# A change to a kernel

A Trainium2 kernel in raw Bass. Each change is traced through the code before it is run; then its result is given, and at the end why.

## The inputs

From the reference program:

~~~python
D_MODEL = 1024
BATCH = 1
SEQ = 512
DEPTH = 1
MIX_WIDTH = D_MODEL
DIFF_WIDTH = MIX_WIDTH // 2
RET_WIDTH = MIX_WIDTH - DIFF_WIDTH
N_DIFF_HEADS = 4
DIFF_V_DIM = DIFF_WIDTH // N_DIFF_HEADS
DIFF_QK_DIM = DIFF_V_DIM // 2
N_RET_HEADS = 4
RET_V_DIM = RET_WIDTH // N_RET_HEADS
RET_QK_DIM = RET_V_DIM // 2
DIFF_QK_COLS = N_DIFF_HEADS * 2 * DIFF_QK_DIM
RET_QK_COLS = N_RET_HEADS * RET_QK_DIM
SPLIT_SIZES = (DIFF_QK_COLS, DIFF_QK_COLS, DIFF_WIDTH, RET_QK_COLS, RET_QK_COLS, RET_WIDTH, RET_WIDTH)
SPLIT_POINTS = (512, 1024, 1536, 1792, 2048, 2560)
IN_COLS = 3072
ROPE_THETA = 500000.0
ROPE_FRACTION = 4
RET_THETA = 10000.0
Q_BLOCK = 128
RET_CHUNK = 128
N_KEYS = 128
N_EXPERTS = N_KEYS * N_KEYS
PEER_HEADS = 8
PEER_TOPK = 16
PEER_KEY_DIM = 256
PEER_TOKEN_BLOCK = 128
EPS = 1e-6
RWKV_HEAD = 64
D_RWKV = D_MODEL // 2
N_RWKV_HEADS = D_RWKV // RWKV_HEAD
DECAY_LORA = 64
AAA_LORA = 64
GATE_LORA = 160
LN_X_EPS = 64e-5
D_CONV = D_MODEL // 2
CONV_WIDTH = 3
def setup_inputs(seed=0):
    out = dict(first_inputs(seed))
    for name, value in second_inputs(seed + 1).items():
        if name != "x":
            out[name + "_2"] = value
    return out
def setup_inputs(seed=0):
    import zlib
    import numpy as np
    out = dict(_drawn_inputs(seed))
    spreads = {}
    factors = {'diff_lambda': 3.791,
     'ret_norm_g': 2.721,
     'b_gate_2': 8.0,
     'w_lora_w_2': 8.0,
     'a0_2': 5.353,
     'k_k_2': 3.568,
     'k_a_2': 3.192,
     'ln_x_w_2': 4.117,
     'ln_x_b_2': 8.0,
     'norm_xattn_2': 8.0,
     'norm_mem_2': 7.927,
     'norm_mlp_2': 6.406}
    for name, (base, spread) in spreads.items():
        noise = np.random.default_rng([zlib.crc32(name.encode()), seed]).standard_normal(out[name].shape)
        drawn = base * np.exp(spread * noise) if base else spread * noise
        out[name] = __import__('jax').numpy.asarray(drawn.astype(out[name].dtype))
    for name, factor in factors.items():
        out[name] = (out[name] * factor).astype(out[name].dtype)
    return out
~~~

## The kernel

This version passes the check below. Parts that the changes do not touch are left out, as marked.

~~~python
import math
import concourse.bass as bass
from concourse import mybir
from contextlib import ExitStack
F32 = mybir.dt.float32
F32R = mybir.dt.float32r
U32 = mybir.dt.uint32
ALU = mybir.AluOpType
ACT = mybir.ActivationFunctionType
AX = mybir.AxisListType
P = 128
T = 512
# ... lines 13 to 29 left out
PICKS = PEER_HEADS * TOPK
# ... lines 31 to 37 left out
GT = 64
# ... lines 39 to 46 left out
        self.sem = ctx.enter_context(nc.semaphore(name))
# ... lines 48 to 54 left out
        self.orders = orders
# ... lines 56 to 79 left out
    def load(self, sp, k, slot, dram, index, free=True):
# ... lines 81 to 121 left out
    def multiply(self, pe, loop, k, per, out, acts, first=True, last=True, chunks=range(C), tokens=T, before_chunk=None):
# ... lines 123 to 134 left out
def build_program(nc, aps, out_t, stop=99):
# ... lines 136 to 139 left out
    rwkv = {k[5:]: v for k, v in aps.items() if k.startswith("rwkv_")}
# ... lines 141 to 143 left out
    with ctx:
# ... lines 145 to 148 left out
        def sb(name, shape, dt=F32, c=None):
            name = fresh(name)
            return (c or ctx).enter_context(nc.sbuf_tensor(name, shape, dt))
# ... lines 152 to 159 left out
        psum = ctx.enter_context(nc.psum_tensor("psum", [P, 8, T], F32))
# ... lines 161 to 293 left out
        def linear(n, acts, evacuate, engine, tokens=T, prologue=False, norm=None, parts=None, more=(), before=None, then=None, along=None):
# ... lines 295 to 300 left out
            def bank(k):
# ... lines 302 to 407 left out
        def scaled(dst, tokens=T):
# ... lines 409 to 545 left out
        with ExitStack() as local, nc.Block() as block:
# ... lines 547 to 663 left out
            def _(dve):
# ... lines 665 to 697 left out
                nc.vector.tensor_reduce(small[:, 2:4], lam_v[:, 0::2, :], AX.X, ALU.add).then_inc(lam_step.sem, 1)
# ... lines 699 to 701 left out
                nc.vector.tensor_scalar(neg_lam, neg_lam, -LAMBDA_INIT, None, ALU.add).then_inc(lam_step.sem, 1)
# ... lines 703 to 707 left out
                for it in range(steps):
# ... lines 709 to 717 left out
                    nc.vector.scalar_tensor_tensor(amap[:, it % 2, :], probs[:, it % 2, 1, :], stats[:, it, 7:8], probs[:, it % 2, 0, :],
                                                   ALU.mult, ALU.add).then_inc(combined.sem, 1)
# ... lines 720 to 728 left out
        with ExitStack() as local, nc.Block() as block:
# ... lines 730 to 778 left out
            def _(act):
                for j in range(HEADS):
                    act.wait_ge(v_turned.sem, TURNS + j + 1)
                    nc.scalar.activation(v_tok[:, j, :], psum[:, 4 + j, :], ACT.Copy).then_inc(v_copied.sem, 1)
# ... lines 783 to 797 left out
                for j in range(HEADS):
                    act.wait_ge(gn_out.sem, gn_out.at(j + 1))
                    nc.scalar.activation(mix_hi[:, j, :], diff_out[:, j, :], ACT.Copy, scale=gain_d).then_inc(split_hi_ready.sem, 1)
# ... lines 801 to 807 left out
            def _(dve):
                def log_decay(h):
                    nc.vector.tensor_scalar(decay[:, h, :], dist[:, 0, :], lgf[:, h:h + 1], None, ALU.mult).then_inc(arg0_ready.sem, 1)
                    dve.wait_ge(arg0_ready.sem, h + 1)
                    nc.vector.scalar_tensor_tensor(decay[:, h, :], dist[:, 1, :], lgf[:, HEADS + h:HEADS + h + 1], decay[:, h, :],
                                                   ALU.mult, ALU.add).then_inc(arg_ready.sem, 1)
# ... lines 814 to 816 left out
                for j, n in enumerate(ret_rotary):
                    dve.wait_ge(rope_cos.sem, ROPES + j + 1)
                    dve.wait_ge(rope_sin.sem, ROPES + j + 1)
                    nc.vector.tensor_tensor(proj[:, n, :], by_cos[:, j, :], by_sin[:, j, :], ALU.add).then_inc(rope_done.sem, 1)
# ... lines 821 to 870 left out
        class Ups:
# ... lines 872 to 880 left out
            def product(self, pe, k):
                self.free_bank(pe, None, k, None)
                weights.multiply(pe, None, k, None, psum[:, self.bank + k % 2, :], (act_hi, act_lo)).then_inc(weights.unit_done.sem, 1)
            def copy(self, act, loop, k, per):
# ... lines 885 to 887 left out
                nc.scalar.activation(self.buffer[:, k % 2, :], psum[:, self.bank + k % 2, :], ACT.Copy).then_inc(up_copied.sem, 1)
# ... lines 889 to 902 left out
        with peer_local, nc.Block() as block:
# ... lines 904 to 913 left out
            place = sb("best_places", [P, PICKS], U32, local)
# ... lines 915 to 951 left out
            def _(act):
                def copy_scores(tile):
# ... lines 954 to 956 left out
                    nc.scalar.activation(scores_sb[:, tile % 2, :, :], psum[:, 0:4, :].rearrange("p b (l n) -> p (b l) n", n=P),
                                         ACT.Copy).then_inc(list_copied.sem, 1)
# ... lines 959 to 965 left out
                for tile in range(TT):
# ... lines 967 to 973 left out
                    nc.scalar.activation(picks_t[:, :, tile * P:(tile + 1) * P], psum[:, 4, 0:3 * P].rearrange("p (r t) -> p r t", r=3),
                                         ACT.Copy).then_inc(picks_copied.sem, 1)
# ... lines 976 to 988 left out
            def _(dve):
                dve.wait_ge(keys_loaded.sem, 32)
                for tile in range(TT):
# ... lines 992 to 1009 left out
                    nc.vector.tensor_tensor(pairs, top_s[:, 0::2, :].unsqueeze(3).to_broadcast([P, PEER_HEADS, TOPK, TOPK]),
                                            top_s[:, 1::2, :].unsqueeze(2).to_broadcast([P, PEER_HEADS, TOPK, TOPK]), ALU.add).then_inc(top.sem, 1)
# ... lines 1012 to 1017 left out
                    for h in range(PEER_HEADS):
                        nc.vector.max_index(place[:, h * TOPK:h * TOPK + 8], best[:, h, 0:8], cand[:, h, :]).then_inc(top.sem, 1)
# ... lines 1020 to 1022 left out
                    for h in range(PEER_HEADS):
                        dve.wait_ge(top.sem, n1 + 1 + 3 * PEER_HEADS + h + 1)
                        nc.vector.max_index(place[:, h * TOPK + 8:(h + 1) * TOPK], best[:, h, 8:16], cand_rest[:, h, :]).then_inc(top.sem, 1)
# ... lines 1026 to 1029 left out
                    nc.vector.tensor_tensor(gates, best[:, :, :], best[:, :, 0:1].to_broadcast([P, PEER_HEADS, TOPK]), ALU.subtract).then_inc(choose.sem, 1)
                    dve.wait_ge(top.sem, n0 + TOP_STEPS)
                    nc.vector.tensor_scalar(place_a[:], place[:], 4, None, ALU.logical_shift_right).then_inc(choose.sem, 1)
                    nc.vector.tensor_scalar(place_b[:], place[:], TOPK - 1, None, ALU.bitwise_and).then_inc(choose.sem, 1)
# ... lines 1034 to 1038 left out
                    for side, one_hots in ((1, first_j), (0, choose)):
                        nc.vector.tensor_tensor(hot[:, side, :, :], iota[:, 0:TOPK].unsqueeze(1).to_broadcast([P, PICKS, TOPK]),
                                                places[:, side, :].unsqueeze(2).to_broadcast([P, PICKS, TOPK]), ALU.is_equal).then_inc(one_hots.sem, 1)
# ... lines 1042 to 1044 left out
                    nc.vector.tensor_reduce(picks[:, 0, :], hot[:, 0, :, :], AX.X, ALU.add).then_inc(choose.sem, 1)
                    dve.wait_ge(second.sem, tile + 1)
                    nc.vector.tensor_reduce(picks[:, 1, :], hot[:, 1, :, :], AX.X, ALU.add).then_inc(choose.sem, 1)
                    dve.wait_ge(gate_exp.sem, tile + 1)
                    nc.vector.tensor_reduce(gate_sum[:, 0, :], gates, AX.X, ALU.add).then_inc(choose.sem, 1)
# ... lines 1050 to 1052 left out
                    nc.vector.tensor_tensor(gates, gates, gate_sum[:, 1, :].unsqueeze(2).to_broadcast([P, PEER_HEADS, TOPK]), ALU.mult).then_inc(choose.sem, 1)
# ... lines 1054 to 1065 left out
        GSTEPS = GT // QUAD
# ... lines 1067 to 1071 left out
        with ExitStack() as local, nc.Block() as block:
# ... lines 1073 to 1134 left out
            def _(act):
                act.sem_inc(gates_stored[0].sem, 16)
                act.sem_inc(gates_stored[1].sem, 16)
                with act.Fori(0, T // LOOP_TOKENS) as i:
                    for u in range(LOOP_UNITS):
                        half = u * C // GSTEPS
                        if u * C % GSTEPS == 0:
                            act.wait_ge(gates_stored[half].sem, i * 16 + 16)
                        weights.hi_step(act, i, u + weights.AHEAD, LOOP_UNITS)
                        for c in range(C):
                            n = u * C + c
                            act.wait_ge(dense_ready.sem, i * LOOP_STEPS + (n + HOTS + 1))
                            nc.scalar.activation(stage[:, half, :, n % GSTEPS * QUAD:(n % GSTEPS + 1) * QUAD],
                                                 psum[:, c % 2, :].rearrange("p (t j) -> p j t", t=QUAD), ACT.Copy).then_inc(dense_copied.sem, 1)
# ... lines 1149 to 1153 left out
            def _(sp):
                load_ups(sp, 0)
                dram, index = weights.source(weights.u0)
                with sp.Fori(0, T // LOOP_TOKENS) as i:
                    for u in range(LOOP_UNITS):
                        weights.load(sp, i * LOOP_UNITS + (u + RING), (weights.u0 + u) % RING, dram, i * LOOP_UNITS + (index + u + RING))
                        ups.store(sp, i, u, LOOP_UNITS)
                        if (u + 1) * C % GSTEPS == 0:
                            half = u * C // GSTEPS
                            sp.wait_ge(dense_copied.sem, i * LOOP_STEPS + ((u + 1) * C + 2))
                            sp.dma_start(gates_dram[i * 2 + half], stage[:, half, :, :].rearrange("p j t -> p (j t)")).then_inc(gates_stored[half].sem, 16)
# ... lines 1165 to 1167 left out
                for half in range(2):
                    sp.wait_ge(gates_stored[half].sem, 16 * (GBLOCKS // 2 + 1))
# ... lines 1170 to 1178 left out
        def feed_forward(groups, acts, function, gates, h_hi, h_lo, raw_act, raw_gated, gate_tile=None, first_group=0):
# ... lines 1180 to 1184 left out
            with nc.Block() as block:
# ... lines 1186 to 1202 left out
                def _(pe):
                    if first:
                        pe.sem_inc(read.sem, RING)
                    with pe.Fori(0, groups) as i:
# ... lines 1207 to 1209 left out
                        for d in range(C):
                            pe.wait_ge(out_free.sem, i * C + (base + d + 1))
                            bank = psum[:, 4 + d % RING, :]
# ... lines 1213 to 1220 left out
                def _(act):
                    def body(i, last):
                        for k in range(per):
# ... lines 1224 to 1227 left out
                            if k < C:
# ... lines 1229 to 1231 left out
                                nc.scalar.activation(h_hi[:, k, :], raw_gated[:, k % 2, :], ACT.Copy).then_inc(ffn_hi.sem, 1)
# ... lines 1233 to 1243 left out
                def _(dve):
                    def body(i, last):
                        for k in range(per):
# ... lines 1247 to 1254 left out
                            if k < C:
# ... lines 1256 to 1259 left out
                                one = raw_act[:, k % 2, :]
                                out = raw_gated[:, k % 2, :]
                                if gates:
                                    one, out = (a.rearrange("p (b t) -> p b t", t=GT) for a in (one, out))
                                nc.vector.tensor_tensor(out, one, other, ALU.mult).then_inc(gated.sem, 1)
# ... lines 1265 to 1269 left out
                            else:
                                d = k - C
                                dve.wait_ge(w.unit_done.sem, i * per + w.done(k))
                                nc.vector.tensor_tensor(x[:, d, :], x[:, d, :], psum[:, 4 + d % RING, :], ALU.add).then_inc(out_free.sem, 1)
# ... lines 1274 to 1285 left out
        def stored_groups(local):
# ... lines 1287 to 1290 left out
            with nc.Block() as block:
# ... lines 1292 to 1336 left out
                def _(act):
# ... lines 1338 to 1340 left out
                    def inner(i, c):
# ... lines 1342 to 1346 left out
                        nc.scalar.activation(inner_hi[:, c, :], group[:, c, :], ACT.Copy).then_inc(ffn_hi.sem, 1)
# ... lines 1348 to 1367 left out
                def _(dve):
# ... lines 1369 to 1378 left out
                    def add(i, d):
                        dve.wait_ge(w.unit_done.sem, w.done(last_group[d]) if i is None else i * C + w.done(first + d))
                        nc.vector.tensor_tensor(x[:, d, :], x[:, d, :], psum[:, 4 + d % RING, :], ALU.add).then_inc(out_free.sem, 1)
# ... lines 1382 to 1441 left out
        def load_rwkv(sp):
            for dst, src in ((vecs[:, 0:40], rwkv["vectors"]), (block_ones[:], rwkv["block_ones"]), (block_avg[:], rwkv["block_average"]),
                             (lora[:, 0, :], rwkv["lora_wa"]), (lora[:, 1, :], rwkv["lora_g"][0:P, :]),
                             (lora[0:32, 2, :], rwkv["lora_g"][P:P + 32, :]), (w0_row[:, :], rwkv["w0"]), (sum_masks[:, :, :], rwkv["sum_masks"])):
                sp.dma_start(dst, src).then_inc(rwkv_loaded.sem, 16)
# ... lines 1447 to 1450 left out
        with ExitStack() as local:
# ... lines 1452 to 1461 left out
            def shift(n):
                nc.vector.wait_ge(shift_diff.sem, n + 2)
                nc.vector.scalar_tensor_tensor(R(n), diff[:, n % 2, :], mu[:, n:n + 1], R(n), ALU.mult, ALU.add).then_inc(shifted.sem, 1)
# ... lines 1465 to 1489 left out
        with ExitStack() as local, nc.Block() as block:
# ... lines 1491 to 1505 left out
            def _(pe):
# ... lines 1507 to 1514 left out
                def lora_products(first):
                    for tile in range(first, first + 2):
                        tokens, j = slice(1 + tile * P, 1 + (tile + 1) * P), tile
# ... lines 1518 to 1532 left out
                def decay_sums(j):
                    for pair in range(2):
# ... lines 1535 to 1538 left out
                            pe.wait_ge(scalar_read.sem, count(scalar_reads, "sums", n - 4))
                        for half in range(2):
                            tile = 2 * pair + half
                            mm = nc.tensor.matmul(psum[:, n % 4, half * 2 * P:(half + 1) * 2 * P], decay_in[:, tile, j * P:(j + 1) * P],
# ... lines 1543 to 1573 left out
            def _(act):
# ... lines 1575 to 1590 left out
                def decays(j):
                    for pair in range(2):
# ... lines 1593 to 1597 left out
                        span = slice(2 * pair * P, 2 * (pair + 1) * P)
                        def two(buf):
                            return buf[:, j % 2, span].rearrange("p (h t) -> p h t", h=2)
                        nc.scalar.activation(two(till), sums[:, :, 0, :], ACT.Exp, scale=-KAPPA)
                        nc.scalar.activation(two(back), sums[:, :, 0, :], ACT.Exp, scale=KAPPA)
                        nc.scalar.activation(two(before), sums[:, :, 1, :], ACT.Exp, scale=-KAPPA)
# ... lines 1604 to 1630 left out
            def _(dve):
# ... lines 1632 to 1636 left out
                def k_steps(first):
# ... lines 1638 to 1641 left out
                    for j in pair:
                        dve.wait_ge(vector_step.sem, count(vector_steps, "factor", j))
                        nc.vector.scalar_tensor_tensor(R(K_ + j), factor[:, j % 2, :], 1.0, R(K_ + j), ALU.add, ALU.mult).then_inc(vector_step.sem, 1)
# ... lines 1645 to 1659 left out
                    dve.wait_ge(scalar_read.sem, count(scalar_reads, "sums", 2 * j + 1))
# ... lines 1661 to 1672 left out
                def convolve(j):
# ... lines 1674 to 1676 left out
                    for behind, tap in ((1, 1), (2, 0)):
                        dve.wait_ge(conv_acc.sem, 3 * j + behind)
                        nc.vector.scalar_tensor_tensor(conv_out[:, j, behind:T], u[:, 0:T - behind], taps[:, j, tap:tap + 1], conv_out[:, j, behind:T],
                                                       ALU.mult, ALU.add).then_inc(conv_acc.sem, 1)
# ... lines 1681 to 1733 left out
        LEVELS = 6
        HALVES = 2 * LEVELS
        pair_mm, pair_done = sig("pair_products_ready"), sig("pair_products_masked")
        inverse_first, inverse_t_first = sig("first_inverse_ready"), sig("first_inverse_t_ready")
        part_ready, times_l, prod_copied = sig("joining_blocks_ready"), sig("l_times_inverse_ready"), sig("l_times_inverse_copied")
        joined, inverse_stepped, stepped = sig("joined_blocks_ready"), sig("inverse_stepped"), sig("inverse_t_stepped")
        unit_added = sig("inverse_t_first_step")
        x0_mm, x0_copied, sa_mm, sa_copied = sig("x0_ready"), sig("x0_copied"), sig("sa_ready"), sig("sa_copied")
        y_mm, y_copied, state_mm, state_done, state_step = sig("y_ready"), sig("y_copied"), sig("state_product_ready"), sig("state_updated"), sig("state_step")
        chunk_masks_loaded = sig("chunk_masks_loaded")
        INVERSE, LOWER, LAK, LRB, LRK = range(5)
        pair_order = [(0, n) for n in range(5)]
        for c in range(TT):
            if c + 1 < TT:
                pair_order += [(c + 1, INVERSE), (c + 1, LOWER)]
            if c:
                pair_order += [(c, LAK), (c, LRB), (c, LRK)]
# ... lines 1751 to 1760 stand in the diff
            x0 = sb("chunk_x0", [P, 8, 64], F32, local)
            sa = sb("chunk_sa", [P, 8, 64], F32, local)
            def at_head(h):
                return (h % 2) * 4 + h // 2
            def rows(h):
                return slice(64 * (h % 2), 64 * (h % 2) + 64)
            def both(b):
                return psum[:, b:b + 2, :].rearrange("p b (h t) -> p (b h) t", t=P)
            def half(buf, g):
# ... lines 1770 to 1789 stand in the diff
                    mm.then_inc(pair_mm.sem, 1)
                def turn_vk(c, b):
                    for n, get in enumerate((lambda j: R(V_ + j), lambda j: R(K_ + j))):
                        for j in range(4):
                            mm = nc.tensor.transpose(psum[:, b + n, j * P:(j + 1) * P], get(j)[:, c * P:(c + 1) * P], ident[:])
                    mm.then_inc(tok_turned.sem, 1)
                def turn_b(c, b):
                    for j in range(4):
                        mm = nc.tensor.transpose(psum[:, b, j * P:(j + 1) * P], bb[:, j, c * P:(c + 1) * P], ident[:])
                    mm.then_inc(tok_turned.sem, 1)
# ... lines 1800 to 1814 stand in the diff
                    for g in range(2):
                        n = c * HALVES + 2 * l + g
                        pe.wait_ge(prod_copied.sem, n + 1)
                        if n >= 2:
                            pe.wait_ge(stepped.sem, n - 1)
# ... lines 1820 to 1831 stand in the diff
                        return psum[:, h % 2, (h // 2) * 64:(h // 2 + 1) * 64]
                    if c:
                        for h in range(8):
                            nc.tensor.matmul(out(h), a_(h, c), state[rows(h), h // 2, :], start=h < 2, stop=False)
                    for h in range(8):
                        mm = nc.tensor.matmul(out(h), lak[:, at_head(h), :], v_t[:, h * 64:(h + 1) * 64], start=not c and h < 2, stop=h >= 6)
# ... lines 1838 to 1844 stand in the diff
                    def out(h):
                        return psum[rows(h), h % 2, (h // 2) * P:(h // 2 + 1) * P]
                    if c:
                        for h in range(8):
                            nc.tensor.matmul(out(h), state[rows(h), h // 2, :], r_(h, c), start=h < 2, stop=False)
                    for h in range(8):
                        nc.tensor.matmul(out(h), sa[:, at_head(h), :], lrb[:, at_head(h), :], start=not c and h < 2, stop=False)
                    for h in range(8):
                        mm = nc.tensor.matmul(out(h), v_t[:, h * 64:(h + 1) * 64], lrk[:, at_head(h), :], start=False, stop=h >= 6)
                    mm.then_inc(y_mm.sem, 1)
                def state_products(c):
                    for h in range(8):
                        out = psum[rows(h), 2 + h % 2, (h // 2) * 64:(h // 2 + 1) * 64]
                        nc.tensor.matmul(out, b_t[:, h * 64:(h + 1) * 64], sa[:, at_head(h), :], start=True, stop=False)
                        mm = nc.tensor.matmul(out, k_t[:, h * 64:(h + 1) * 64], v_t[:, h * 64:(h + 1) * 64], start=False, stop=True)
                    mm.then_inc(state_mm.sem, 1)
                def after(c, s):
                    if c:
                        if s == 0:
                            pe.wait_ge(pair_done.sem, pairs_until(c, LOWER) if c == 1 else pairs_until(c - 1, LRK))
# ... lines 1865 to 1868 left out
                        if s == 1:
                            pe.wait_ge(x0_copied.sem, c)
                            pe.wait_ge(stepped.sem, HALVES * c)
# ... lines 1872 to 1877 left out
                    if c + 1 < TT:
                        if s == 4:
                            if c:
                                pe.wait_ge(y_copied.sem, c)
                            else:
                                pe.wait_ge(pair_done.sem, pairs_until(0, LRK))
                            pair(c + 1, INVERSE)
                        if s == 5:
                            if c:
                                pe.wait_ge(state_step.sem, 2 * c - 1)
                            pair(c + 1, LOWER)
                    if 0 < c < TT:
                        if s == 6:
                            if c + 1 < TT:
                                pe.wait_ge(pair_done.sem, pairs_until(c + 1, INVERSE))
# ... lines 1893 to 1895 left out
                        if s == 7:
                            if c + 1 < TT:
                                pe.wait_ge(pair_done.sem, pairs_until(c + 1, LOWER))
# ... lines 1899 to 1901 left out
                        if s == 8:
                            pe.wait_ge(pair_done.sem, pairs_until(c, LAK))
                            pair(c, LRK)
                        if s == 9:
                            pe.wait_ge(pair_done.sem, pairs_until(c, LRB))
                            turn_vk(c, 2)
                        if s == 10:
                            pe.wait_ge(pair_done.sem, pairs_until(c, LRK))
                            turn_b(c, 0)
                pair(0, INVERSE)
                pair(0, LOWER)
                turn_vk(0, 4)
                turn_b(0, 6)
                for n in (LAK, LRB, LRK):
                    pe.wait_ge(pair_done.sem, n - 1)
                    pair(0, n)
                pe.wait_ge(tok_copied.sem, 2)
                for c in range(TT):
                    for l in range(LEVELS):
# ... lines 1921 to 1927 left out
            def _(act):
                def turned(c):
                    b = 2 if c else 4
                    act.wait_ge(tok_turned.sem, 2 * c + 1)
                    nc.scalar.activation(by_token[:, 0:2, :], psum[:, b:b + 2, :], ACT.Copy).then_inc(tok_copied.sem, 1)
                def turned_b(c):
                    act.wait_ge(tok_turned.sem, 2 * c + 2)
                    nc.scalar.activation(b_t, psum[:, 0 if c else 6, :], ACT.Copy).then_inc(tok_copied.sem, 1)
                def after(c, s):
                    if c:
                        if s == 0:
                            act.wait_ge(x0_mm.sem, c)
                            nc.scalar.activation(x0[:, :, :].rearrange("p (g h) v -> p g (h v)", g=2), psum[:, 0:2, 0:256], ACT.Copy).then_inc(x0_copied.sem, 1)
                        if s == 1:
                            act.wait_ge(sa_mm.sem, c)
                            nc.scalar.activation(sa[:, :, :].rearrange("p h v -> p (h v)"), psum[:, 2, :], ACT.Copy).then_inc(sa_copied.sem, 1)
                        if s == 2:
                            act.wait_ge(y_mm.sem, c)
                            for g in range(2):
                                part_rows = slice(64 * g, 64 * g + 64)
                                copied = nc.scalar.activation(y[part_rows, :, (c - 1) * P:c * P], bank4(g)[part_rows, :, :], ACT.Copy)
                            copied.then_inc(y_copied.sem, 1)
                    if 0 < c < TT:
                        if s == 9:
                            turned(c)
                        if s == 10:
                            turned_b(c)
                turned(0)
                turned_b(0)
                for c in range(TT):
# ... lines 1958 to 1988 stand in the diff
            @block.vector
            def _(dve):
# ... lines 1991 to 2001 stand in the diff
                        part_rows = slice(64 * g, 64 * g + 64)
                        new = psum[part_rows, 2 + g, 0:256].rearrange("p (h v) -> p h v", v=64)
                        if c:
                            step = nc.vector.tensor_tensor(state[part_rows, :, :], state[part_rows, :, :], new, ALU.add)
                        else:
                            step = nc.vector.tensor_copy(state[part_rows, :, :], new)
                    step.then_inc(state_step.sem, 1)
                    dve.wait_ge(state_step.sem, 2 * c + 1)
                    nc.vector.tensor_tensor(state[:, :, :], state[:, :, :], mid_decay[:, 1, :, c].unsqueeze(2).to_broadcast([P, 4, 64]),
                                            ALU.mult).then_inc(state_step.sem, 1)
                    dve.wait_ge(state_step.sem, 2 * c + 2)
                    nc.vector.tensor_tensor(state[:, :, :], state[:, :, :], mid_decay[:, 0, :, c + 1].unsqueeze(2).to_broadcast([P, 4, 64]),
                                            ALU.mult).then_inc(state_done.sem, 1)
                def after(c, s):
                    if s == 3 and c:
                        step_state(c - 1)
                    if c + 1 < TT:
                        if s == 4:
                            masked(c + 1, INVERSE)
                        if s == 5:
                            masked(c + 1, LOWER)
                            unit_diagonal(c + 1)
                    if c:
                        if s == 6:
                            masked(c, LAK)
                        if s == 7:
# ... lines 2028 to 2034 stand in the diff
                for n in (LAK, LRB, LRK):
                    masked(0, n)
                for c in range(TT):
                    for l in range(LEVELS):
                        after(c, 2 * l)
# ... lines 2040 to 2047 stand in the diff
            for j in range(4):
                cols = slice(j * P, (j + 1) * P)
                nc.tensor.matmul(psum[:, 4 + j, :], lora[:, 1, cols], R(G_), start=True, stop=False)
                nc.tensor.matmul(psum[:, 4 + j, :], lora[0:32, 2, cols], rw[0:32, G_ + 1, 1:T + 1], start=False, stop=True).then_inc(gate_product.sem, 1)
        def finish_y(dve):
            for j in range(4):
                dve.wait_ge(gn_out.sem, gn_out.at(j + 1))
                nc.vector.tensor_scalar(y[:, j, :], y[:, j, :], lnw[:, j:j + 1], lnb[:, j:j + 1], ALU.mult, ALU.add).then_inc(out_step.sem, 1)
            for j in range(4):
                dve.wait_ge(out_step.sem, j + 1)
                nc.vector.tensor_tensor(y[:, j, :], y[:, j, :], bonus[:, j, :], ALU.add).then_inc(out_step.sem, 1)
# ... lines 2059 to 2080 left out
        with ExitStack() as local, nc.Block() as block:
# ... lines 2082 to 2116 left out
            def _(act):
                for n, (hi, lo, c, part, gain) in enumerate(operands):
                    nc.scalar.activation(hi[:, c, :], part, ACT.Copy, scale=1.0 if gain is None else gain).then_inc(pre_hi.sem, 1)
                act.wait_ge(gate_bias_loaded.sem, 16)
                act.sem_inc(gate_a.sem, 2)
                with act.Fori(0, C // turn) as i:
                    for q in range(turn):
# ... lines 2124 to 2131 left out
                        nc.scalar.activation(inner_hi[:, bass.ds(i * turn + q, 1), :], merged[:, q % 2, :].unsqueeze(1), ACT.Copy).then_inc(merged_hi_ready.sem, 1)
            @block.vector
            def _(dve):
                for n, (hi, lo, c, part, gain) in enumerate(operands):
                    dve.wait_ge(pre_hi.sem, pre_hi.at(n + 1))
                    if gain is None:
                        nc.vector.tensor_tensor(lo[:, c, :], part, hi[:, c, :].bitcast(F32), ALU.subtract).then_inc(pre_lo.sem, 1)
                    else:
                        nc.vector.scalar_tensor_tensor(lo[:, c, :], part, gain, hi[:, c, :].bitcast(F32),
                                                       ALU.mult, ALU.subtract).then_inc(pre_lo.sem, 1)
                with dve.Fori(0, C // turn) as i:
                    for q in range(turn):
# ... lines 2144 to 2152 left out
                        nc.vector.tensor_tensor(merged[:, q % 2, :], gated_b[:, 0, :], gated_b[:, 1, :], ALU.add).then_inc(merged_f.sem, 1)
                        dve.wait_ge(merged_hi_ready.sem, i * turn + (q + 1))
                        nc.vector.tensor_tensor(inner_lo[:, bass.ds(i * turn + q, 1), :], merged[:, q % 2, :].unsqueeze(1),
# ... lines 2156 to 2159 left out
        def add_to_x(loop, k, bank):
            return nc.vector.tensor_tensor(x[:, at(loop, k), :], x[:, at(loop, k), :], bank, ALU.add)
# ... lines 2162 to 2193 left out
        with ExitStack() as local, nc.Block() as block:
# ... lines 2195 to 2239 left out
            def _(act):
                for n in range(2 * MT):
                    act.wait_ge(v_m_turned.sem, n + 1)
                    nc.scalar.activation(v_m[:, n // 2, (n % 2) * T:(n % 2 + 1) * T], psum[:, 4 + n % 2, :], ACT.Copy).then_inc(v_m_copied.sem, 1)
# ... lines 2244 to 2250 left out
                for it in range(XH * TT):
# ... lines 2252 to 2257 left out
                    nc.scalar.activation(pr_t[:, h % 2, :, tile * P:(tile + 1) * P], psum[:, 3, 0:M].rearrange("p (m t) -> p m t", m=MT),
                                         ACT.Copy).then_inc(x_copied.sem, 1)
                    if tile == TT - 1:
                        for e in range(2):
                            act.wait_ge(x_out.sem, 2 * h + e + 1)
                            nc.scalar.activation(out_f[:, 2 * h + e, :], psum[:, 6 + e, :], ACT.Copy).then_inc(x_out_copied.sem, 1)
# ... lines 2264 to 2299 left out
def constants():
# ... lines 2301 to 2303 left out
    def rope(inv, dim, block):
        half = len(inv)
# ... lines 2306 to 2324 left out
    blocks = np.kron(np.eye(2, dtype=f), np.ones((64, 64), f))
# ... lines 2326 to 2397 left out
def kernel(**inputs):
# ... lines 2399 to 2403 left out
    aps = {k: nc.dram_tensor("in_" + k, v.shape, mybir.dt.from_np(v.dtype), kind="ExternalInput").ap() for k, v in arrays.items()}
# ... lines 2405 to 2409 left out
~~~

## The check

Each version is built for the chip and then run in the instruction-level simulator with its race detector on. The run must end, and the outputs must be finite and agree with the reference within bounds. A version can fail by a data race, a semaphore race, a deadlock, NaN or inf, wrong values, a read of memory that it has not written, or a refusal by the build. The simulator fills memory that was never written with NaN and refuses most reads of bytes that still belong to an earlier tile.

## Change 1, to the kernel above

~~~diff
--- before.py
+++ after.py
@@ -1751,10 +1751,13 @@
         def pairs_until(c, n):
             return pair_order.index((c, n)) + 1
         with ExitStack() as local, nc.Block() as block:
-            masks = sb("chunk_masks", [P, 11, P], F32, local)
-            lak, lrb, lrk, prod, part = (sb(n, [P, 8, P], F32, local) for n in (
-                "chunk_lak", "chunk_lrb", "chunk_lrk", "chunk_l_inverse", "chunk_l_part"))
-            lows, invs, invs_t = ([sb(n, [P, 8, P], F32, local) for _ in range(2)] for n in ("chunk_l_t", "chunk_inverse", "chunk_inverse_t"))
+            B = P // 2
+            masks = sb("chunk_masks", [P, 2, P], F32, local)
+            block_masks = sb("block_masks", [P, 11, B], F32, local)
+            lak, lrb, lrk, inv_t_all = (sb(n, [P, 8, P], F32, local) for n in ("chunk_lak", "chunk_lrb", "chunk_lrk", "chunk_inverse_t_all"))
+            prod, part = (sb(n, [P, 8, B], F32, local) for n in ("chunk_l_inverse", "chunk_l_part"))
+            lows, crosses, invs, invs_t = ([sb(n, [P, 8, B], F32, local) for _ in range(2)] for n in (
+                "chunk_l_t", "chunk_l_t_across", "chunk_inverse", "chunk_inverse_t"))
             by_token = sb("rwkv_by_token", [P, 3, T], F32, local)
             v_t, k_t, b_t = by_token[:, 0, :], by_token[:, 1, :], by_token[:, 2, :]
             state = sb("state", [P, 4, 64], F32, local)
@@ -1770,20 +1773,42 @@
                 return buf[:, 4 * g:4 * g + 4, :]
             def bank4(b):
                 return psum[:, b, :].rearrange("p (h t) -> p h t", t=P)
+            def blocks4(b):
+                return psum[:, b, 0:4 * B].rearrange("p (h t) -> p h t", t=B)
+            def blocks8(b):
+                return psum[:, b, :].rearrange("p (h t) -> p h t", t=B)
             def mask(m, n):
                 return masks[:, m, :].unsqueeze(1).to_broadcast([P, n, P])
+            def block_mask(m, n):
+                return block_masks[:, m, :].unsqueeze(1).to_broadcast([P, n, B])
+            def of(b):
+                return slice(b * B, (b + 1) * B)
             def pair_bank(n):
                 return 2 * (n % 2)
             @block.sync
             def _(sp):
-                sp.dma_start(masks[:, :, :], rwkv["chunk_masks"]).then_inc(chunk_masks_loaded.sem, 16)
+                for b in range(2):
+                    sp.dma_start(block_masks[of(b), :, :], rwkv["chunk_masks"][of(b), :, of(b)]).then_inc(chunk_masks_loaded.sem, 16)
+                sp.dma_start(masks[:, :, :], rwkv["chunk_masks"][:, 0:2, :]).then_inc(chunk_masks_loaded.sem, 16)
             @block.tensor
             def _(pe):
                 def a_(h, c): return kk[rows(h), h // 2, c * P:(c + 1) * P]
                 def b_(h, c): return bb[rows(h), h // 2, c * P:(c + 1) * P]
                 def k_(h, c): return rw[rows(h), K_ + h // 2, 1 + c * P:1 + (c + 1) * P]
                 def r_(h, c): return rw[rows(h), R_ + h // 2, 1 + c * P:1 + (c + 1) * P]
+                def blocks_of_pair(c, n):
+                    one, two = ((a_, b_), (b_, a_))[n]
+                    blocks = [(0, 0, 0), (1, 1, 0)] + [(0, 1, 1)] * (n == LOWER)
+                    for h in range(0, 8, 2):
+                        for left, right, bank in blocks:
+                            for e in range(2):
+                                mm = nc.tensor.matmul(psum[of(left), pair_bank(n) + bank, at_head(h + e) * B:(at_head(h + e) + 1) * B],
+                                                      one(h + e, c)[:, of(left)], two(h + e, c)[:, of(right)], start=True, stop=True)
+                    mm.then_inc(pair_mm.sem, 1)
                 def pair(c, n):
+                    if n in (INVERSE, LOWER):
+                        blocks_of_pair(c, n)
+                        return
                     one, two = ((a_, b_), (b_, a_), (k_, a_), (b_, r_), (k_, r_))[n]
                     for h in range(8):
                         mm = nc.tensor.matmul(both(pair_bank(n))[:, at_head(h), :], one(h, c), two(h, c), start=True, stop=True)
@@ -1800,15 +1825,21 @@
                 def times_inverse(c, l):
                     low, inv = lows[c % 2], invs[c % 2]
                     for g in range(2):
-                        n = c * HALVES + 2 * l + g
-                        pe.wait_ge(part_ready.sem, n + 1)
+                        if l < LEVELS - 1:
+                            pe.wait_ge(part_ready.sem, (c * (LEVELS - 1) + l) * 2 + g + 1)
                         if l == 0:
                             pe.wait_ge(inverse_first.sem, c + 1)
                         else:
                             pe.wait_ge(inverse_stepped.sem, (c * (LEVELS - 1) + l - 1) * 2 + g + 1)
                         for h in range(g, 8, 2):
-                            mm = nc.tensor.matmul(psum[:, 4 + g, (h // 2) * P:(h // 2 + 1) * P], part[:, at_head(h), :], inv[:, at_head(h), :],
-                                                  start=True, stop=True)
+                            cols = slice((h // 2) * B, (h // 2 + 1) * B)
+                            if l < LEVELS - 1:
+                                for b in range(2):
+                                    mm = nc.tensor.matmul(psum[of(b), 4 + g, cols], part[of(b), at_head(h), :], inv[of(b), at_head(h), :],
+                                                          start=True, stop=True)
+                            else:
+                                mm = nc.tensor.matmul(psum[of(1), 4 + g, cols], crosses[c % 2][of(0), at_head(h), :], inv[of(0), at_head(h), :],
+                                                      start=True, stop=True)
                         mm.then_inc(times_l.sem, 1)
                 def join(c, l):
                     inv_t = invs_t[c % 2]
@@ -1820,12 +1851,19 @@
                         if l == 0:
                             pe.wait_ge(inverse_t_first.sem, c + 1)
                         for h in range(g, 8, 2):
-                            mm = nc.tensor.matmul(psum[:, 6 + g, (h // 2) * P:(h // 2 + 1) * P], prod[:, at_head(h), :], inv_t[:, at_head(h), :],
-                                                  start=True, stop=True)
+                            cols = slice((h // 2) * B, (h // 2 + 1) * B)
+                            if l < LEVELS - 1:
+                                for b in range(2):
+                                    mm = nc.tensor.matmul(psum[of(b), 6 + g, cols], prod[of(b), at_head(h), :], inv_t[of(b), at_head(h), :],
+                                                          start=True, stop=True)
+                            else:
+                                mm = nc.tensor.matmul(psum[of(0), 6 + g, cols], prod[of(1), at_head(h), :], inv_t[of(1), at_head(h), :],
+                                                      start=True, stop=True)
                         if l < LEVELS - 1:
                             for h in range(g, 8, 2):
-                                mm = nc.tensor.matmul(psum[:, 4 + g, (h // 2) * P:(h // 2 + 1) * P], inv_t[:, at_head(h), :], prod[:, at_head(h), :],
-                                                      start=True, stop=True)
+                                for b in range(2):
+                                    mm = nc.tensor.matmul(psum[of(b), 4 + g, (h // 2) * B:(h // 2 + 1) * B], inv_t[of(b), at_head(h), :],
+                                                          prod[of(b), at_head(h), :], start=True, stop=True)
                         mm.then_inc(joined.sem, 1)
                 def x0_products(c):
                     def out(h):
@@ -1838,7 +1876,7 @@
                     mm.then_inc(x0_mm.sem, 1)
                 def sa_products(c):
                     for h in range(8):
-                        mm = nc.tensor.matmul(psum[:, 2, at_head(h) * 64:(at_head(h) + 1) * 64], invs_t[c % 2][:, at_head(h), :], x0[:, at_head(h), :],
+                        mm = nc.tensor.matmul(psum[:, 2, at_head(h) * 64:(at_head(h) + 1) * 64], inv_t_all[:, at_head(h), :], x0[:, at_head(h), :],
                                               start=True, stop=True)
                     mm.then_inc(sa_mm.sem, 1)
                 def y_products(c):
@@ -1958,31 +1996,37 @@
                     for l in range(LEVELS):
                         for g in range(2):
                             act.wait_ge(times_l.sem, c * HALVES + 2 * l + g + 1)
-                            nc.scalar.activation(half(prod, g), bank4(4 + g), ACT.Copy).then_inc(prod_copied.sem, 1)
+                            made = slice(0, P) if l < LEVELS - 1 else of(1)
+                            nc.scalar.activation(half(prod, g)[made, :, :], blocks4(4 + g)[made, :, :], ACT.Copy).then_inc(prod_copied.sem, 1)
                         after(c, 2 * l)
                         after(c, 2 * l + 1)
+                    act.wait_ge(stepped.sem, c * HALVES + 2 * (LEVELS - 1))
+                    for b in range(2):
+                        nc.scalar.activation(inv_t_all[of(b), :, of(b)], invs_t[c % 2][of(b), :, :], ACT.Copy)
                 for s in range(3):
                     after(TT, s)
             @block.gpsimd
             def _(pool):
                 def first(c):
                     pool.wait_ge(pair_done.sem, pairs_until(c, LOWER))
-                    nc.gpsimd.tensor_tensor(invs_t[c % 2][:, :, :], lows[c % 2][:, :, :], mask(8, 8), ALU.mult).then_inc(unit_added.sem, 1)
+                    nc.gpsimd.tensor_tensor(invs_t[c % 2][:, :, :], lows[c % 2][:, :, :], block_mask(8, 8), ALU.mult).then_inc(unit_added.sem, 1)
                     pool.wait_ge(unit_added.sem, c + 1)
-                    nc.gpsimd.tensor_tensor(invs_t[c % 2][:, :, :], invs_t[c % 2][:, :, :], mask(10, 8), ALU.add).then_inc(inverse_t_first.sem, 1)
+                    nc.gpsimd.tensor_tensor(invs_t[c % 2][:, :, :], invs_t[c % 2][:, :, :], block_mask(10, 8), ALU.add).then_inc(inverse_t_first.sem, 1)
                 def joining(c, l):
                     for g in range(2):
-                        n = c * HALVES + 2 * l + g
-                        if n >= 2:
-                            pool.wait_ge(times_l.sem, n - 1)
-                        nc.gpsimd.tensor_tensor(half(part, g), half(lows[c % 2], g), mask(2 + l, 4), ALU.mult).then_inc(part_ready.sem, 1)
-                pool.wait_ge(chunk_masks_loaded.sem, 16)
+                        if l:
+                            pool.wait_ge(times_l.sem, c * HALVES + 2 * (l - 1) + g + 1)
+                        elif c:
+                            pool.wait_ge(times_l.sem, (c - 1) * HALVES + 2 * (LEVELS - 2) + g + 1)
+                        nc.gpsimd.tensor_tensor(half(part, g), half(lows[c % 2], g), block_mask(2 + l, 4), ALU.mult).then_inc(part_ready.sem, 1)
+                nc.gpsimd.memset(inv_t_all[of(1), :, of(0)], 0.0)
+                pool.wait_ge(chunk_masks_loaded.sem, 48)
                 for c in range(TT):
                     if c:
                         first(c)
                     else:
                         pool.wait_ge(pair_done.sem, pairs_until(0, LOWER))
-                    for l in range(LEVELS):
+                    for l in range(LEVELS - 1):
                         joining(c, l)
                         if l == 0 and c == 0:
                             first(0)
@@ -1991,11 +2035,16 @@
                 def masked(c, n):
                     dst, m = ((invs[c % 2], 9), (lows[c % 2], 0), (lak, 0), (lrb, 1), (lrk, 1))[n]
                     dve.wait_ge(pair_mm.sem, pairs_until(c, n))
+                    if n == LOWER:
+                        nc.vector.tensor_copy(crosses[c % 2][of(0), :, :], blocks8(pair_bank(n) + 1)[of(0), :, :])
+                    if n in (INVERSE, LOWER):
+                        nc.vector.tensor_tensor(dst[:, :, :], blocks8(pair_bank(n)), block_mask(m, 8), ALU.mult).then_inc(pair_done.sem, 1)
+                        return
                     nc.vector.tensor_tensor(dst[:, :, :], both(pair_bank(n)), mask(m, 8), ALU.mult).then_inc(pair_done.sem, 1)
                 def unit_diagonal(c):
                     inv = invs[c % 2]
                     dve.wait_ge(pair_done.sem, pairs_until(c, INVERSE))
-                    nc.vector.tensor_tensor(inv[:, :, :], inv[:, :, :], mask(10, 8), ALU.add).then_inc(inverse_first.sem, 1)
+                    nc.vector.tensor_tensor(inv[:, :, :], inv[:, :, :], block_mask(10, 8), ALU.add).then_inc(inverse_first.sem, 1)
                 def step_state(c):
                     dve.wait_ge(state_mm.sem, c + 1)
                     for g in range(2):
@@ -2028,7 +2077,7 @@
                             masked(c, LRB)
                         if s == 8:
                             masked(c, LRK)
-                dve.wait_ge(chunk_masks_loaded.sem, 16)
+                dve.wait_ge(chunk_masks_loaded.sem, 48)
                 masked(0, INVERSE)
                 masked(0, LOWER)
                 unit_diagonal(0)
@@ -2040,8 +2089,10 @@
                         for g in range(2):
                             dve.wait_ge(joined.sem, c * HALVES + 2 * l + g + 1)
                             if l < LEVELS - 1:
-                                nc.vector.tensor_tensor(half(invs[c % 2], g), half(invs[c % 2], g), bank4(4 + g), ALU.add).then_inc(inverse_stepped.sem, 1)
-                            nc.vector.tensor_tensor(half(invs_t[c % 2], g), half(invs_t[c % 2], g), bank4(6 + g), ALU.add).then_inc(stepped.sem, 1)
+                                nc.vector.tensor_tensor(half(invs[c % 2], g), half(invs[c % 2], g), blocks4(4 + g), ALU.add).then_inc(inverse_stepped.sem, 1)
+                                nc.vector.tensor_tensor(half(invs_t[c % 2], g), half(invs_t[c % 2], g), blocks4(6 + g), ALU.add).then_inc(stepped.sem, 1)
+                            else:
+                                nc.vector.tensor_copy(half(inv_t_all, g)[of(0), :, of(1)], blocks4(6 + g)[of(0), :, :]).then_inc(stepped.sem, 1)
                         after(c, 2 * l + 1)
         gate_product, out_step = sig("rwkv_gate_ready"), sig("rwkv_out_step")
         def gate_products(pe):
~~~

### Trace

**Step 1. The hunks.**
- Allocation: `B = 64`; `masks` [P,2,P], new `block_masks` [P,11,64], `inv_t_all` [P,8,P], `crosses` ×2; `prod`, `part`, `lows`, `invs`, `invs_t` shrink to [P,8,64].
- Helpers and loads: three DMAs on `chunk_masks_loaded`; `blocks_of_pair` writes PSUM banks 0 (INVERSE) and 2, 3 (LOWER).
- `times_inverse`: new `part_ready` count, 64×64 matmuls into banks 4+g, last level from `crosses`.
- `join`: 64×64 matmuls into banks 6+g and 4+g.
- `sa_products` reads `inv_t_all`.
- ScalarE: `prod` copy narrowed; new copies into `inv_t_all`.
- GpSimd: block masks, `joining` waits, a memset, wait 48, five levels.
- VectorE `masked`, `unit_diagonal`, wait 48.
- VectorE level step: the last level copies into `inv_t_all`.

**Step 2. Space and loads.** `inv_t_all` adds 4 KiB, `crosses` 4 KiB and `block_masks` 2.75 KiB. Eight buffers drop by 2 KiB each and `masks` by 4.5 KiB, so the total shrinks. Three DMAs give 3 × 16 = 48, and both engines wait for 48. Each source row ends in a contiguous run of 64 or 128 elements. VectorE's `mask(m, 8)` now uses only m = 0, 1, inside [P,2,P].

**Step 3. Counts.** TT = 512/128 = 4, HALVES = 12. `part_ready` gets 5 × 2 = 10 increments a chunk. TensorE waits `(c*5 + l)*2 + g + 1`: 1 at (0,0,0), 10 at (0,4,1), 11 at (1,0,0), 40 at (3,4,1). These match. `joining` overwrites `half(part, g)` after `times_l` reaches `c*12 + 2(l-1) + g + 1`; at c=0, l=1, g=0 that is 1, the level-0 reader. At l=0, c=1 it waits 8+g+1 = 9 or 10, the level-4 reader, the last one to use `part`. `times_l`, `joined`, `prod_copied` and `stepped` keep 12 a chunk. No wait here exceeds what is sent.

**Step 4. Do two row tiles write one bank in `blocks_of_pair`?**
`for e in range(2): mm = nc.tensor.matmul(psum[of(left), pair_bank(n) + bank, at_head(h + e) * B:...], one(h + e, c)[:, of(left)], ...)`.
Take c=0, INVERSE, h=0, block (0,0,0).
- e=0: operands come from `rows(0)` = partitions 0–63. The output is `psum[0:64, 0, 0:64]`.
- e=1: operands come from `rows(1)` = partitions 64–127. `at_head(1)` = 4, so the output is `psum[0:64, 0, 256:320]`.

These two matmuls are consecutive, sit in different row tiles, and write bank 0, quadrants 0 and 1. No semaphore wait stands between them. The Trainium skill, "PSUM — Partial Sum Buffer", states that different row tiles may not access one bank at the same time, that software must synchronise them, and that two such writes of one tiling mode into one bank × quadrant were measured to raise the collision error. The Trainium skill, "TensorE: Matmul & The Clock Gate", states that matmuls of different row groups start about 4 ns apart and overlap, so program order does not separate them.

The old `pair` kept them apart: `both(b)[:, at_head(h), :]` put even heads (slots 0–3) in bank b and odd heads (slots 4–7) in bank b+1. At 64 columns a head, all eight slots now fall in one bank. `pair(0, INVERSE)` is the first call in the TensorE stream, and the pattern repeats for every h, block and chunk. This is a bank conflict on the first changed matmuls.

**Step 5. The same question for `times_inverse` and `join`.** For b=0 the operands are on partitions 0–63 and the output is `psum[0:64, 4+g, cols]`; for b=1 both are on 64–127. The bank is shared and the quadrants are disjoint. At the last level, `crosses[of(0)]` (row tile 0) writes `psum[of(1), 4+g]`, which row tile 64 wrote at level 4's join. The `inverse_stepped` wait, (c*5+4)*2+g+1, follows `joined` and separates them. In `join`, row tile 64 writes `psum[of(0), 6+g]` after `stepped >= n - 1`, which closes that pair. Every matmul is `start=True, stop=True`, so no group loses its bits.

**Step 6. Reads of unwritten bytes.** `blocks8(0)` and `blocks8(2)` are fully written: two partition halves × 8 × 64 columns. `blocks8(3)[of(0)]` is written by block (0,1,1). At the last level only `prod[of(1)]` is written and only `prod[of(1)]` is read. `inv_t_all` has four quarters: two diagonal ones from ScalarE, the upper right from VectorE, the lower left from the memset. All are covered by a writer.

**Step 7. `crosses` copy.** `nc.vector.tensor_copy(crosses[c % 2][of(0), :, :], ...)` carries no increment. The next VectorE instruction increments `pair_done`. TensorE reads `crosses` at l=5, after `inverse_stepped` from later VectorE work, so a chain runs through later increments of the same queue. The copy itself has no completion signal.

**Step 8. The memset.** `nc.gpsimd.memset(inv_t_all[of(1), :, of(0)], 0.0)` has no increment. TensorE waits on later GpSimd `part_ready` increments before `sa_products(0)`. That order again leans on later instructions of the queue.

**Step 9. ScalarE copies into `inv_t_all`.** `act.wait_ge(stepped.sem, c * HALVES + 2 * (LEVELS - 1))` is 10 at c=0 and 46 at c=3, the end of level 4, so the read of `invs_t` is ordered. The two copies increment nothing. The reader `sa_products(c - 1)` stands behind `pe.wait_ge(x0_copied.sem, c)` and `pe.wait_ge(stepped.sem, HALVES * c)` at s == 1; its call line is left out. `x0_copied` comes from a later ScalarE instruction, `after(c+1, 0)`, which waits only on `x0_mm`. So no increment sits on the copies themselves, and the order rests on the queue.

The reverse hazard: at c=1 the copies overwrite what `sa_products(0)` read. ScalarE has passed `act.wait_ge(sa_mm.sem, 1)` in `after(1, 1)` by then, which closes it. VectorE's last-level copy follows `joined`, sent by later matmuls that end in program order.

GpSimd's `first(c+2)` rewrites `invs_t[c % 2]`, which ScalarE read. It waits `pair_done` for (c+2, LOWER). That pair follows `y_copied >= c+1` on TensorE, a later ScalarE increment, so this is another indirect chain.

**Step 10. Values.** The last level forms `crosses.T @ inv[of(0)]` and then `prod[of(1)].T @ inv_t[of(1)]` into the upper right quarter. The old path multiplied `lows` by mask 0 and mask 7; the new one takes the raw block. The mask contents are left out, so a sign in them cannot be checked.

**Step 11. Weighing.** Counts, space and written bytes hold. The fault met first is step 4: back-to-back matmuls from row tiles 0 and 64 into bank 0, quadrants 0–1, with no wait, present on every schedule from `pair(0, INVERSE)` on. Behind it rank the unsignalled writes of steps 7 to 9, which are possible races only, and the unchecked sign of step 10. The forecast is a PSUM bank conflict, reported as a data race.

Verdict before the run: it fails with a data race (chance of passing: 27 in 100).

### Result

The version failed with a data race.

~~~text
PsumBankConflict: PSUM bank conflict (core 0): PE WRITE(psum) and the earlier PE WRITE(psum) both use PSUM bank 0, partitions 0-31, and nothing orders them: the earlier instruction is PE instruction #8773 and engine PE is only synchronized with PE instructions through #8772. PSUM collision: two Tensor Engine matmuls from different row tiles (stationary operands at SBUF partitions 0 and 64, tiling mode 64x64) write the same PSUM bank quadrant (partitions 0-63 and 0-63) without ordering. The PE array runs different row tiles of one tiling mode concurrently; on trn2 this is NRT error 1004 (PSUM_COLLISION) at 4 or more fp32 columns per matmul and silently wrong sums at 1-2 columns.
Prior Instruction I-11665 :  PE Matmult out=[dt.float32@psum_set:[[4096, 64], [1, 64]]] in=[dt.float32@rwkv_b_set:[[2048, 64], [1, 64]], dt.float32@rwkv_kk_set:[[2048, 64], [1, 64]]] start_tensor_calc=True stop_tensor_calc=True tile_size=(64, 64) tile_position=(0, 0) 
Current Instruction I-11666 :  PE Matmult out=[dt.float32@psum_set+256:[[4096, 64], [1, 64]]] in=[dt.float32@rwkv_b_set+131072:[[2048, 64], [1, 64]], dt.float32@rwkv_kk_set+131072:[[2048, 64], [1, 64]]] start_tensor_calc=True stop_tensor_calc=True tile_size=(64, 64) tile_position=(64, 0) 
~~~

## Trying a fix

Step 4 found this fault. The message's tiles at SBUF partitions 0 and 64 are its heads e=0 and e=1 of `blocks_of_pair`, both in bank 0; offset +256 is slot 4. Even and odd heads need separate banks again, and `masked` must read that layout.

~~~diff
--- before.py
+++ after.py
@@ -1801,7 +1801,8 @@
                     blocks = [(0, 0, 0), (1, 1, 0)] + [(0, 1, 1)] * (n == LOWER)
                     for h in range(0, 8, 2):
-                        for left, right, bank in blocks:
+                        for left, right, across in blocks:
+                            slot = 4 * across + h // 2
                             for e in range(2):
-                                mm = nc.tensor.matmul(psum[of(left), pair_bank(n) + bank, at_head(h + e) * B:(at_head(h + e) + 1) * B],
+                                mm = nc.tensor.matmul(psum[of(left), pair_bank(n) + e, slot * B:(slot + 1) * B],
                                                       one(h + e, c)[:, of(left)], two(h + e, c)[:, of(right)], start=True, stop=True)
                     mm.then_inc(pair_mm.sem, 1)
@@ -2037,7 +2038,10 @@
                     dve.wait_ge(pair_mm.sem, pairs_until(c, n))
                     if n == LOWER:
-                        nc.vector.tensor_copy(crosses[c % 2][of(0), :, :], blocks8(pair_bank(n) + 1)[of(0), :, :])
+                        for g in range(2):
+                            nc.vector.tensor_copy(half(crosses[c % 2], g)[of(0), :, :], blocks8(pair_bank(n) + g)[of(0), 4:8, :])
                     if n in (INVERSE, LOWER):
-                        nc.vector.tensor_tensor(dst[:, :, :], blocks8(pair_bank(n)), block_mask(m, 8), ALU.mult).then_inc(pair_done.sem, 1)
+                        for g in range(2):
+                            done = nc.vector.tensor_tensor(half(dst, g), blocks4(pair_bank(n) + g), block_mask(m, 4), ALU.mult)
+                        done.then_inc(pair_done.sem, 1)
                         return
                     nc.vector.tensor_tensor(dst[:, :, :], both(pair_bank(n)), mask(m, 8), ALU.mult).then_inc(pair_done.sem, 1)
~~~

Each row tile now has its own bank: even heads in `pair_bank(n)`, odd heads in the next, as in the old `pair`. Diagonal blocks take columns 0–255 and cross blocks 256–511, all written before being read. `pair_done` still rises once a pair, after both banks are read, so no count or space changes. The first fault may have hidden a race on the copies without increments, or a sign in the left-out masks; both look less likely than a pass. Chance of passing: 82 in 100.

The patched version failed with a data race.

~~~text
RaceCondition: Serialization hazard (Pool instruction with Q7 core 0 writing SBUF partitions 64-79 then Pool instruction with Q7 core 4 writing SBUF partitions 64-79): the earlier instruction is Pool instruction #234 and engine Pool is only synchronized with Pool instructions through #233 when the current instruction issues; two Q7 cores both reading, or both writing, the same 16 SBUF partitions at the same time can corrupt data and hang the Pool engine (seen on trn2 hardware). Make the Pool engine wait for the earlier instruction's completion before it issues the current one.
Earlier instruction:
I-13610 :  PL Memset out=[dt.float32@chunk_inverse_t_all_set+65536:[[1024, 64], [128, 8], [1, 64]]] mode=Const constant=0 
Current instruction:
[cut]
~~~

### A second try, on top of the first

The run shows the first fault gone and a second one that it hid: the bank conflict no longer appears, and the message now names Pool. Pool counts its Q7 cores from an operand's start partition, so the change's `nc.gpsimd.memset(inv_t_all[of(1), :, of(0)], 0.0)`, starting at 64, gives partitions 64–79 to core 0. The current instruction is cut; by program order it is likely the first `joining` write to `part`, starting at 0, whose core 4 owns 64–79. Between them stand waits on `chunk_masks_loaded` and `pair_done`, neither of which shows the memset finished. A repair needs a Pool wait on it, or another engine. VectorE avoids a new semaphore, and `sa_products` already waits on its `stepped`. The other printed Pool operands here start at partition 0.

~~~diff
--- before.py
+++ after.py
@@ -2021,5 +2021,4 @@
                             pool.wait_ge(times_l.sem, (c - 1) * HALVES + 2 * (LEVELS - 2) + g + 1)
                         nc.gpsimd.tensor_tensor(half(part, g), half(lows[c % 2], g), block_mask(2 + l, 4), ALU.mult).then_inc(part_ready.sem, 1)
-                nc.gpsimd.memset(inv_t_all[of(1), :, of(0)], 0.0)
                 pool.wait_ge(chunk_masks_loaded.sem, 48)
                 for c in range(TT):
@@ -2082,4 +2081,5 @@
                         if s == 8:
                             masked(c, LRK)
+                nc.vector.memset(inv_t_all[of(1), :, of(0)], 0.0)
                 dve.wait_ge(chunk_masks_loaded.sem, 48)
                 masked(0, INVERSE)
~~~

No printed Pool operand in this block starts past partition 0 any more, so each core keeps its own 16 partitions. The memset precedes all VectorE work that raises `stepped`, which TensorE awaits before reading `inv_t_all`; the other writers touch other quarters. No semaphore count or space total changes. What remains is a race on the copies without increments, or wrong values from a sign in the left-out masks. Both seem less likely than a pass. Chance of passing: 84 in 100.

The patched version passed the check.

The run confirms both repairs together in the simulator; the patched version was not run on a chip. The patch cures both faults. It gives up Pool's share in clearing `inv_t_all`, the single VectorE instruction per `INVERSE` or `LOWER` mask or cross copy, and the single bank of an `INVERSE` pair, which takes banks 0 and 1 again. The second try's "`sa_products` already waits on its `stepped`" guesses: the call's line is left out. The memset's move was not tested without the bank split. The second try's "A repair needs a Pool wait on it, or another engine" is too narrow: a Pool memset over all 128 partitions, starting at 0, would also keep each core on its own partitions, if ScalarE's copy into the quarter that it then also clears is ordered after it.

## Why change 1 failed

Two faults stood in the change. For the first, the rule is in the Trainium skill, "PSUM — Partial Sum Buffer": two TensorE writes from different row tiles of one tiling mode into one bank × quadrant collide unless software orders them. The old `both(pair_bank(n))[:, at_head(h), :]` protected the pairs: 128 columns a head put even heads in one bank and odd heads in the next. At 64 fp32 columns a matmul, the same conflict is error 1004 on a chip (not run).

For the second, a Pool compute instruction counts its Q7 cores from the start partition of its operand. Two such instructions that start at different partitions can put different cores on the same 16 partitions, and Pool's program order does not hold the later one back. The hazard is real on trn2. Before the change, this block's printed Pool instructions all started at partition 0, so each core kept its own partitions.

The trace in hindsight. The forecast was right, and step 4 decided the first run. Step 8 looked at the memset only for the missing increment towards TensorE; it did not ask which Q7 cores its operand selects beside the next Pool instruction, so the second fault went unseen. The patched version keeps the `crosses` and `inv_t_all` copies of steps 7 and 9 without an increment, and the race detector accepts those chains; this settles nothing about the chip. It still takes the raw cross block and agrees with the reference within bounds, which answers the sign doubt of step 10 for this check. Step 9 rested on the left-out call of `sa_products`, and step 10 on left-out mask contents.

To carry over. When a change narrows matmul outputs so that more of them fit in one PSUM bank, list for matmuls with no wait between them the operands' start partition and the output's bank and quadrant. Different row tiles of one tiling mode that write one bank quadrant need separate banks or quadrants, one start partition for their operands, or a wait or an explicit drain between them. For a new Pool instruction, compare its start partition with its neighbours': where the difference puts two cores both reading, or both writing, on the same 16 partitions, wait for the earlier instruction's completion, start both at the same partition, or use another engine.
